# A change to a kernel

A Trainium2 kernel in raw Bass. Each change is traced through the code before it is run; then its result is given, and at the end why.

## The inputs

From the reference program:

~~~python
D_MODEL = 1024
BATCH = 1
SEQ = 256
DEPTH = 2
N_A_LAYERS = DEPTH // 2
RET_HEADS = D_MODEL // 256
RET_DK = 256
RET_DV = 512
RET_CHUNK = 128
ATT_HEADS = D_MODEL // 128
ATT_HD = 128
MOBA_BLOCK = 256
MOBA_TOPK = 3
MOBA_QCHUNK = 16
D_FF = 2816
N_EXPERTS = 8
MOE_TOP_K = 2
D_FF_EXPERT = 3584
ALPHA = (2 * DEPTH) ** 0.25
BETA = (8 * DEPTH) ** -0.25
LN_EPS = 1e-5
GN_EPS = 1e-6
NEG_INF = -1e30
kernel_name = 'hybrid_retnet_moba_yoco_moe'
_drawn_inputs = setup_inputs
def setup_inputs(seed: int = 0) -> dict:
    key = jax.random.key(seed)
    ks = jax.random.split(key, 16)
    D = D_MODEL
    n_a = N_A_LAYERS
    n_b = DEPTH - n_a
    n_dense = (DEPTH + 1) // 2
    n_moe = DEPTH // 2
    qk_w = RET_HEADS * RET_DK
    v_w = RET_HEADS * RET_DV
    def nrm(k, shape, scale):
        return jax.random.normal(k, shape, jnp.float32) * scale
    x = nrm(ks[0], (BATCH, SEQ, D), 1.0)
    ln_g = 1.0 + nrm(ks[1], (DEPTH, 2, D), 0.02)
    ln_b = nrm(ks[2], (DEPTH, 2, D), 0.02)
    col_scale = jnp.concatenate([jnp.ones((2 * qk_w,), jnp.float32),
                                 jnp.full((v_w,), BETA, jnp.float32),
                                 jnp.ones((v_w,), jnp.float32)])
    ret_w_in = nrm(ks[3], (n_a, D, 2 * qk_w + 2 * v_w), D ** -0.5) * col_scale
    ret_gn_g = 1.0 + nrm(ks[4], (n_a, v_w), 0.02)
    ret_gn_b = nrm(ks[5], (n_a, v_w), 0.02)
    ret_w_out = nrm(ks[6], (n_a, v_w, D), BETA * v_w ** -0.5)
    kv_scale = jnp.concatenate([jnp.ones((D,), jnp.float32), jnp.full((D,), BETA, jnp.float32)])
    kv_w = nrm(ks[7], (D, 2 * ATT_HEADS * ATT_HD), D ** -0.5) * kv_scale
    moba_w_q = nrm(ks[8], (n_b, D, ATT_HEADS * ATT_HD), D ** -0.5)
    moba_w_out = nrm(ks[9], (n_b, ATT_HEADS * ATT_HD, D), BETA * D ** -0.5)
    ffn_w_in = nrm(ks[10], (n_dense, D, 2 * D_FF), D ** -0.5)
    ffn_w_out = nrm(ks[11], (n_dense, D_FF, D), BETA * D_FF ** -0.5)
    moe_router = nrm(ks[12], (n_moe, D, N_EXPERTS), D ** -0.5)
    moe_w_in = nrm(ks[13], (n_moe, N_EXPERTS, D, 2 * D_FF_EXPERT), D ** -0.5)
    moe_w_out = nrm(ks[14], (n_moe, N_EXPERTS, D_FF_EXPERT, D), BETA * D_FF_EXPERT ** -0.5)
    return {'x': x, 'ln_g': ln_g, 'ln_b': ln_b,
            'ret_w_in': ret_w_in, 'ret_gn_g': ret_gn_g, 'ret_gn_b': ret_gn_b, 'ret_w_out': ret_w_out,
            'kv_w': kv_w, 'moba_w_q': moba_w_q, 'moba_w_out': moba_w_out,
            'ffn_w_in': ffn_w_in, 'ffn_w_out': ffn_w_out,
            'moe_router': moe_router, 'moe_w_in': moe_w_in, 'moe_w_out': moe_w_out}
def setup_inputs(seed=0):
    import zlib
    import numpy as np
    out = dict(_drawn_inputs(seed))
    spreads = {}
    factors = {'ret_gn_g': 7.605, 'ret_gn_b': 8.0}
    for name, (base, spread) in spreads.items():
        noise = np.random.default_rng([zlib.crc32(name.encode()), seed]).standard_normal(out[name].shape)
        drawn = base * np.exp(spread * noise) if base else spread * noise
        out[name] = __import__('jax').numpy.asarray(drawn.astype(out[name].dtype))
    for name, factor in factors.items():
        out[name] = (out[name] * factor).astype(out[name].dtype)
    return out
~~~

## The kernel

This version passes the check below. Parts that the changes do not touch are left out, as marked.

~~~python
import math
from contextlib import ExitStack
import concourse.bass as bass
import concourse.mybir as mybir
ALU = mybir.AluOpType
ACT = mybir.ActivationFunctionType
AX = mybir.AxisListType
F32 = mybir.dt.float32
F32R = mybir.dt.float32r
U32 = mybir.dt.uint32
I32 = mybir.dt.int32
P = 128
BANK = 512
RAW = 6
SPLIT = 3
AHEAD = 3
UNIT = 2048
PIECES = 4
WARM = (10, 12)
ROUTER_WARM = (12, 3, 6, 3)
ALIGN = 512
LN_EPS, GN_EPS = 1e-5, 1e-6
NEVER = 3e38
def build(nc, x, ln_g, ln_b, ret_w_in, ret_gn_g, ret_gn_b, ret_w_out, kv_w, moba_w_q, moba_w_out,
          ffn_w_in, ffn_w_out, moe_router, moe_w_in, moe_w_out, out):
    _, SEQ, D = x.shape
    T = SEQ // P
    KD = D // P
    DEPTH = ln_g.shape[0]
    ALPHA = (2 * DEPTH) ** 0.25
    RH = D // 256
    VW = ret_w_out.shape[1]
    DV = VW // RH
    RIN = ret_w_in.shape[2]
    AH = D // P
    FF = ffn_w_out.shape[1]
    FB = 256
    NFB = FF // FB
    EX = moe_router.shape[2]
    EFF = moe_w_out.shape[2]
    NEB = EFF // BANK
    assert T == 2 and KD == 8 and DV == BANK and NFB % 2 == 1 and EX == 8
    U_RET_IN = 0
    U_RET_OUT = U_RET_IN + RIN // BANK * 2
    U_FFN = U_RET_OUT + VW // P // 2
    U_KVQ = U_FFN + 3 * NFB
    U_ATT_OUT = U_KVQ + 3 * D // BANK * 2
    U_MOE = U_ATT_OUT + KD // 2
    MRAW = 8
    MSPLIT = 4
    JOB_UNITS = 42
    JOBS = EX
    W = 2 * BANK
    BLOCK_UNITS = [4, 4, 4, 2]
    BIG_STREAM = [(part, b, q) for part, b in (("gate", 0), ("up", 0), ("gate", 1), ("out", 0), ("up", 1), ("gate", 2),
                                               ("out", 1), ("up", 2), ("gate", 3), ("up", 3), ("out", 2), ("out", 3))
                  for q in range(BLOCK_UNITS[b])]
    assert EFF == 3 * W + BANK and len(BIG_STREAM) == JOB_UNITS and U_MOE % SPLIT == 0 and JOB_UNITS % RAW == 0
    HALF = P // 2
    POSITION = [0, 4, 1, 5, 2, 6, 3, 7]
    FIRST_SMALL = 4
    SMALL = [position >= FIRST_SMALL for position in POSITION]
    BIGS, SMALLS = SMALL.count(False), SMALL.count(True)
    FIRST_KEY = 1 << 14
    assert not SMALL[0] and SMALL[-1]
    BIG_SILU = {3: (0, 0), 4: (0, 1), 11: (1, 0), 12: (1, 1), 23: (2, 0), 24: (2, 1), 33: (3, 0)}
    BIG_MUL = {7: (0, 0), 8: (0, 1), 19: (1, 0), 20: (1, 1), 31: (2, 0), 32: (2, 1), 35: (3, 0)}
    BIG_TURN = {8: (0, 0), 10: (0, 1), 20: (1, 0), 22: (1, 1), 32: (2, 0), 34: (2, 1), 37: (3, 0)}
    BIG_LO = {9: (0, 0), 11: (0, 1), 21: (1, 0), 23: (1, 1), 33: (2, 0), 35: (2, 1), 38: (3, 0)}
    def units_of(j, part, b):
        return [(j, part, b, q) for q in range(BLOCK_UNITS[b])]
    LAST = len(BLOCK_UNITS) - 1
    STREAM, START = [], {}
    for phase in range(JOBS * (LAST + 1)):
        pair, b, j = phase // (2 * (LAST + 1)), phase // 2 % (LAST + 1), 2 * (phase // (2 * (LAST + 1))) + phase % 2
        START[j, b] = len(STREAM)
        if phase == JOBS * (LAST + 1) - 1:
            STREAM += units_of(j, "gate", b) + units_of(j, "up", b) + units_of(j - 1, "out", b)
            STREAM += units_of(j, "out", b - 1) + units_of(j, "out", b)
        else:
            before_out = [] if j < 2 and b == 0 else units_of(j, "out", b - 1) if b else units_of(j - 2, "out", LAST)
            STREAM += units_of(j, "gate", b) + before_out + units_of(j, "up", b)
    END = {(j, part, b): n for n, (j, part, b, q) in enumerate(STREAM)}
    assert len(STREAM) == len(set(STREAM)) == JOBS * JOB_UNITS
    BIG_BLOCKS = [(j, b) for j in range(0, JOBS, 2) for b in range(LAST + 1)]
    SMALL_BLOCKS = [(j + 1, b) for j, b in BIG_BLOCKS]
    BIG_HALVES = [(j, b, half) for j, b in BIG_BLOCKS for half in range(BLOCK_UNITS[b] // 2)]
    SILU_AT = {END[j, "gate", b] + half: (j, b, half) for j, b, half in BIG_HALVES}
    MUL_AT = {END[j, "up", b] + half: (j, b, half) for j, b, half in BIG_HALVES}
    TURN_AT = {END[j, "up", b] + 2 + half: (j, b, half) for j, b, half in BIG_HALVES}
    LO_AT = {END[j, "up", b] + 3 + half: (j, b, half) for j, b, half in BIG_HALVES}
# ... lines 92 to 98 stand in the diff
    SMALL_HI_AT = {END[j, "up", b] + 3: (j, b) for j, b in SMALL_BLOCKS}
    SMALL_LO_AT = {END[j, "up", b] + 5: (j, b) for j, b in SMALL_BLOCKS}
    GATHER_AT = {START[j, b] + i: (pair, k) for pair in range(1, JOBS // 2)
                 for k, (j, b, i) in enumerate([(2 * pair - 2, 1, 5), (2 * pair - 2, 1, 7), (2 * pair - 2, 1, 9),
                                                (2 * pair - 2, 2, 5), (2 * pair - 2, 2, 7), (2 * pair - 2, 2, 9),
                                                (2 * pair - 2, 3, 3), (2 * pair - 2, 3, 5)])}
    SEL_AT = {START[j - j % 2, 2] + 1 + 3 * (j % 2): j for j in range(JOBS)}
    Y_AT = {END[j, "out", LAST]: j for j in range(JOBS - 1)}
    SCATTER_AT = {END[j, "out", LAST] + (4 + 4 * t if j < JOBS - 2 else 3 + 3 * t): (j, t) for j in range(JOBS - 1) for t in range(T)}
    ADD_AT = {n + 1: jt for n, jt in SCATTER_AT.items()}
    FIRST_GATHER = 5
    assert len(GATHER_AT) == KD * (JOBS // 2 - 1) and max(ADD_AT) == len(STREAM) and max(SMALL_LO_AT) < len(STREAM)
    QK_DRAINED = 4 + RH
    DR_XT = [0, QK_DRAINED + RH, QK_DRAINED + RH + 4, QK_DRAINED + RH + 14]
    FILLED_XT = [0, 4, 8, 12]
    ret_in = ret_w_in.rearrange("a (k p) n -> p (a k) n", p=P)
    ret_out = ret_w_out.rearrange("a (k p) n -> p (a k) n", p=P)
    kv_in = kv_w.rearrange("(k p) n -> p k n", p=P)
    q_in = moba_w_q.rearrange("a (k p) n -> p (a k) n", p=P)
    att_out = moba_w_out.rearrange("a (k p) n -> p (a k) n", p=P)
    ffn_in = ffn_w_in.rearrange("a (k p) n -> p (a k) n", p=P)
    ffn_out = ffn_w_out.rearrange("a (k p) n -> p (a k) n", p=P)
    moe_in = moe_w_in.rearrange("a e (k p) n -> p (a e k) n", p=P)
    moe_out = moe_w_out.rearrange("a e (k p) n -> p (a e k) n", p=P)
    router_in = moe_router.rearrange("a (k p) n -> p (a k) n", p=P)
    x_rows = x.rearrange("b (t p) d -> p (b t) d", p=P)
    out_rows = out.rearrange("b (t p) d -> p (b t) d", p=P)
    KVQ_DRAINED = DR_XT[2] + 4
    LAST_SUM = [U_FFN - 1, U_KVQ - 1, U_MOE - 1]
    IN_SLOTS = 24
    QK_UNITS = 8
    ctx = ExitStack()
    with ctx:
        def sem(name):
            return ctx.enter_context(nc.semaphore(name))
        map_at = [(nc.sbuf_base + 31) // 32 * 32]
        def place(name, shape, dt=F32, at=None):
            size = (math.prod(shape[1:]) * 4 + 31) // 32 * 32
            line = ALIGN if size >= ALIGN else 32
            start = (map_at[0] + line - 1) // line * line if at is None else at
            assert start + size <= nc.sbuf_usable_end, name
            if at is None:
                map_at[0] = start + size
            return nc.alloc_sbuf_tensor_at(name, shape, dt, offset=start), start
        raw, _ = place("raw", [P, RAW, UNIT])
        whi, _ = place("whi", [P, SPLIT, UNIT], F32R)
        wlo, _ = place("wlo", [P, SPLIT, UNIT], F32R)
        h, _ = place("h", [P, T, D])
        xT_hi, xT_at = place("xT_hi", [P, KD, SEQ], F32R)
        xT_lo, _ = place("xT_lo", [P, KD, SEQ], F32R)
        xT, _ = place("xT", [P, KD, SEQ], at=xT_at)
        ident, _ = place("ident", [P, P])
        eps, _ = place("eps", [P, 2])
        row_sum, _ = place("row_sum", [P, T])
        neg_mean, _ = place("neg_mean", [P, T])
        square_sum, _ = place("square_sum", [P, T])
        std, _ = place("std", [P, T])
        spare, _ = place("spare", [P, 1])
        rstd, _ = place("rstd", [P, T])
        router, _ = place("router", [P, KD, EX])
        iota_expert, _ = place("iota_expert", [P, EX])
        area = map_at[0]
        qkT, _ = place("qkT", [P, 2 * KD, SEQ])
        zT_hi, zT_at = place("zT_hi", [P, VW // P, SEQ], F32R)
        vals, vals_at = place("vals", [P, RH, T, DV])
        zT_lo, _ = place("zT_lo", [P, VW // P, SEQ], F32R, at=vals_at)
        gated, _ = place("gated", [P, RH, T, DV])
        decay, _ = place("decay", [P, RH, SEQ])
        attT, _ = place("attT", [P, 2, 3 * P])
        gn, _ = place("gn", [P, 2, 2, DV])
        normed, _ = place("normed", [P, T, DV])
        gstats, _ = place("gstats", [P, T, 6])
        gmv, _ = place("gmv", [P, T, 2])
        gstd, _ = place("gstd", [P, T])
        grstd, _ = place("grstd", [P, T])
        map_at[0] = area
        ln_gb, ln_gb_at = place("ln_gb", [P, 2, D])
        ones, _ = place("ones", [P, P])
        before, _ = place("before", [P, P])
        iota_slot, _ = place("iota_slot", [P, P])
# ... lines 179 to 328 left out
        gate_summed = sem("gate_summed")
        small_silu = sem("small_silu")
# ... lines 331 to 370 left out
        MOE_UNITS = JOBS * JOB_UNITS
# ... lines 372 to 401 left out
        def blocks(j, b):
            return 4 * (j // 2) + b + 1
        def turn_bank(j, b, half):
            if j == 0 and b == 0:
                return 4 + half
            return 3 if b == LAST else 2 + half
# ... lines 408 to 411 left out
        def gT_small_of(j, b):
            return gT_last if (j, b) == (JOBS - 1, LAST) else gT_small
        GATHERS = gathers(JOBS // 2)
        BIG_COPIES = KD * (JOBS // 2 - 1)
        block = ctx.enter_context(nc.Block())
        @block.sync
        def _(sp):
# ... lines 419 to 478 left out
            with sp.If(more > 0):
                for p in range(JOBS):
# ... lines 481 to 491 left out
        def _(pool):
# ... lines 493 to 564 left out
            for pair in range(1, JOBS // 2):
# ... lines 566 to 570 left out
            pool.wait_ge(unit_used, U_MOE + END[JOBS - 2, "up", 1] + 1)
            load_ln(3)
        @block.scalar
        def _(act):
# ... lines 575 to 763 left out
            def copy_rows(n):
# ... lines 765 to 771 left out
                if n in UP_AT:
                    j, b = UP_AT[n]
                    moe_unit_done(n)
                    act.wait_ge(gate_turned, blocks(j, b))
# ... lines 776 to 778 left out
            def big_drains(n):
                if n in SILU_AT:
                    j, b, half = SILU_AT[n]
                    moe_unit_done(END[j, "gate", b])
                    if blocks(j, b) > 1:
                        act.wait_ge(up_turned, blocks(j, b) - 1)
# ... lines 785 to 789 left out
            def small_drains(n):
                if n in GATE_TURN_AT:
                    j, b = GATE_TURN_AT[n]
                    c = 2 * BLOCK_UNITS[b]
                    act.wait_ge(gate_turned, blocks(j, b))
                    if blocks(j, b) > 1:
                        act.wait_ge(small_lo, blocks(j, b) - 1)
                    nc.scalar.activation(act_small[:, 0:c * HALF].rearrange("p (c n) -> p c n", c=c),
                                         turned_gate()[:, 0:c, 1, :], ACT.Copy).then_inc(gate_half, 1)
                if n in SMALL_SILU_AT:
                    j, b = SMALL_SILU_AT[n]
                    w = BLOCK_UNITS[b] * P
                    act.wait_ge(gate_summed, blocks(j, b))
                    nc.scalar.activation(act_small[:, 0:w], act_small[:, 0:w], ACT.Silu).then_inc(small_silu, 1)
                if n in SMALL_HI_AT:
# ... lines 805 to 807 left out
                    act.wait_ge(small_mul, blocks(j, b))
# ... lines 809 to 857 left out
            with act.If(more > 0):
                with act.Fori(0, JOBS) as p:
# ... lines 860 to 863 left out
                    copy_selT(JOBS + p, 7)
# ... lines 865 to 883 left out
        def _(dve):
# ... lines 885 to 1190 left out
            def add_scattered(scatters, t, gate, row_sums=None, at=6):
                dve.wait_ge(scattered, scatters + t + 1)
                nc.vector.scalar_tensor_tensor(out=h[:, t, :], in0=ps[:, at:at + 2, :].rearrange("p b n -> p (b n)"),
                                               scalar=gate, in1=h[:, t, :],
# ... lines 1195 to 1200 left out
            def big_drains(n):
# ... lines 1202 to 1205 left out
                if n in MUL_AT:
                    j, b, half = MUL_AT[n]
                    dve.wait_ge(unit_used, U_MOE + END[j, "up", b] + 1)
                    dve.wait_ge(big_silu, 7 * (j // 2) + 2 * b + half + 1)
                    times_up(half)
            def small_drains(n):
                if n in SMALL_LO_AT:
# ... lines 1213 to 1215 left out
                    dve.wait_ge(small_hi, blocks(j, b))
                    lo_of(gT[:, 0:c, HALF:P], act_small[:, 0:c * HALF].rearrange("p (c n) -> p c n", c=c),
                          gT[:, 0:c, 0:HALF]).then_inc(small_lo, 1)
                if n in GATE_SUM_AT:
# ... lines 1220 to 1222 left out
                    dve.wait_ge(gate_half, blocks(j, b))
                    nc.vector.tensor_tensor(rows, rows, turned_gate()[:, 0:c, 0, :], ALU.add).then_inc(gate_summed, 1)
                if n in SMALL_MUL_AT:
                    j, b = SMALL_MUL_AT[n]
                    w = BLOCK_UNITS[b] * P
                    dve.wait_ge(small_silu, blocks(j, b))
                    dve.wait_ge(up_turned, blocks(j, b))
# ... lines 1230 to 1263 left out
            drain_y(JOBS - 1, 6, y_hi_last, y_lo_last)
            dve.wait_ge(over_ready, 1)
            more = dve.value_load(over[0:1, 0:1], min_val=0, max_val=1)
            with dve.If(more > 0):
                with dve.Fori(0, JOBS) as p:
                    for t in range(T):
                        add_scattered(T * (JOBS - 1) + T * p, t, gate_of[:, t, bass.ds(p, 1)])
                    dve.wait_ge(selT_done, JOBS + p)
# ... lines 1272 to 1287 left out
                    drain_y(JOBS + p, 4, y_hi_last, y_lo_last)
            jobs = JOBS * more
            for t in range(T):
                add_scattered(T * (JOBS - 1) + T * jobs, t, gate_of[:, t, bass.ds(jobs, 1)], row_sum[:, t:t + 1],
                              6 * (1 - t))
                dve.wait_ge(summed, T * (JOBS - 1) + T * jobs + t + 1)
# ... lines 1294 to 1297 left out
        def _(pe):
# ... lines 1299 to 1554 left out
                    pe.wait_ge(oT_lo_done, 1)
                    out_product(U_ATT_OUT, 0, *oT_chunks(0), True, False)
            pe.wait_ge(oT_lo_done, AH // 2 - 1)
            out_product_end(range(U_ATT_OUT + 1, U_MOE), [oT_chunks(i) for i in range(1, KD // 2)], 3,
                            (oT_lo_done, AH // 2))
            pe.wait_ge(router_landed, 16)
            pe.wait_ge(tables, 6)
            for t in range(T):
                if t == 1:
                    warm_up(ROUTER_WARM[0], 1)
                    transposes_x(3, t)
                    warm_up(ROUTER_WARM[1], 1)
                drained(DR_XT[3] + t + 1)
                for k in range(KD):
                    last = pe.matmul(ps[:, t, 0:EX], xT[:, k, t * P:(t + 1) * P], router[:, k, :],
                                     start=(k == 0), stop=(k == KD - 1), skip_group_check=True)
                last.then_inc(logit_done, 1)
            pe.wait_ge(member_ready, 1)
            pe.matmul(ps[:, 2, 0:EX], before[:, :], member[:, 0, :], start=True, stop=True).then_inc(rank_done, 1)
            pe.matmul(ps[:, 3, 0:EX], ones[:, :], member[:, 0, :], start=True, stop=False, skip_group_check=True)
            warm_up(ROUTER_WARM[2], 6)
            pe.wait_ge(member_ready, 2)
            pe.matmul(ps[:, 3, 0:EX], before[:, :], member[:, 1, :], start=False, stop=True,
                      skip_group_check=True).then_inc(rank_done, 1)
            def gather_step(k, dst, chosen, w):
                for s, src in enumerate((h_hi, h_lo)):
                    for t in range(T):
                        last = pe.matmul(dst[:, s * w:(s + 1) * w], src[:, t, k * P:(k + 1) * P], chosen[:, t, 0:w],
                                         start=(t == 0), stop=(t == T - 1))
                return last
            def gather_first_small():
                pe.wait_ge(sel_second, T)
                for k in range(KD):
                    last = gather_step(k, ps[:, 6 + k // 4, k % 4 * P:(k % 4 + 1) * P], sel[:, 0, :, P:2 * P], HALF)
                    if k % 4 == 3:
                        last.then_inc(gathered, 1)
            def gather_pair(n):
                pair, k = GATHER_AT[n]
                pe.wait_ge(big_silu, halves(2 * pair - 2, 1 + k // 3))
                if k == 0:
                    pe.wait_ge(sel_ready, 2 * T * pair)
                pe.wait_ge(small_copied, gathers(pair) + k)
                gather_step(k, ps[:, 1, :], sel[:, pair % 2], P + HALF).then_inc(gathered, 1)
            def turn_sel(chosen, at):
                for t in range(T):
                    last = pe.transpose(ps[:, at, t * P:(t + 1) * P], chosen[:, t, :].bitcast(F32), ident[:, :])
                last.then_inc(selT_done, 1)
            def scatter(t, chosen, hi, lo, at):
                for half in range(2):
                    n = slice(half * BANK, (half + 1) * BANK)
                    pe.matmul(ps[:, at + half, :], chosen[:, t * P:(t + 1) * P], hi[:, n], start=True, stop=False)
                    last = pe.matmul(ps[:, at + half, :], chosen[:, t * P:(t + 1) * P], lo[:, n],
                                     start=False, stop=True)
                last.then_inc(scattered, 1)
            def pieces(b, q):
                if b < 3:
                    return [(2 * q + c, half, c * W + half * BANK) for c in range(2) for half in range(2)]
                return [(4 * q + c, 0, c * BANK) for c in range(4)]
            def big_product(part, b, q, x, hi, lo):
                if part == "out":
                    for c in range(2):
                        for half in range(2):
                            w = slice((2 * c + half) * BANK, (2 * c + half + 1) * BANK)
                            last = passes(ps[:, 4 + half, :], gT_hi[:, 2 * q + c, :], gT_lo[:, 2 * q + c, :],
                                          hi[:, w], lo[:, w],
                                          b == 0 and q == 0 and c == 0, b == LAST and q == 1 and c == 1)
                else:
                    for k, half, col in pieces(b, q):
                        w = slice(col, col + BANK)
                        last = passes(ps[:, 2 * (part == "up") + half, :], x[:, k, 0, :], x[:, k, 1, :],
                                      hi[:, w], lo[:, w], k == 0, k == KD - 1)
                last.then_inc(unit_used, 1)
            def hidden_turn(half, at):
                for k in range(4):
                    last = pe.transpose(ps[:, at, k * P:(k + 1) * P],
                                        act4[:, half * BANK + k * P:half * BANK + (k + 1) * P], ident[:, :])
                last.then_inc(big_turned, 1)
            def big_unit(n):
                j, part, b, q = STREAM[n]
                if q == 0 and part == "gate":
# ... lines 1635 to 1641 stand in the diff
                if q == 0 and part == "up" and blocks(j, b) > 1:
                    pe.wait_ge(small_mul, blocks(j, b) - 1)
                    pe.wait_ge(up_copied, 7 * (j // 2) + 2 * b)
                    if b == 2:
                        pe.wait_ge(selT_ready, j + 2)
                if part == "out" and q % 2 == 0:
                    pe.wait_ge(big_lo, 7 * (j // 2) + 2 * b + q // 2 + 1)
                    if b == 0 and q == 0 and j > 0:
                        pe.wait_ge(summed, T * (j - 1))
                pe.wait_ge(lo_done, U_MOE + n + 1)
                big_product(part, b, q, xg_big[j // 2 % 2], *moe_split(n))
            def big_turn(n):
                if n in TURN_AT:
                    j, b, half = TURN_AT[n]
                    pe.wait_ge(big_mul, 7 * (j // 2) + 2 * b + half + 1)
                    hidden_turn(half, turn_bank(j, b, half))
            def both(dst, a, hi, lo, start, stop):
                pe.matmul(dst, a, hi, start=start, stop=False, skip_group_check=True)
                return pe.matmul(dst, a, lo, start=False, stop=stop, skip_group_check=True)
            def small_unit(n):
                j, part, b, q = STREAM[n]
                hi, lo = moe_split(n)
                if q == 0 and part == "gate":
                    pe.wait_ge(big_silu, halves(j, b))
                    if b == 0:
                        pe.wait_ge(small_copied, gathers(j // 2 + 1) if j > 1 else 2)
                    elif gathered_by(START[j, b]):
                        pe.wait_ge(small_copied, gathered_by(START[j, b]))
                if q == 0 and part == "up":
                    if b == LAST or j == 1 and b == 0:
                        pe.wait_ge(big_mul, halves(j, b))
                    else:
                        pe.wait_ge(big_lo, halves(j, b))
                if q == 0 and part == "out":
                    pe.wait_ge(small_lo, blocks(j, b))
                    if b == 0 and j > 1:
                        pe.wait_ge(summed, T * (j - 1))
                pe.wait_ge(lo_done, U_MOE + n + 1)
                if part == "out":
                    for c in range(2):
                        for half in range(2):
                            w = slice((2 * c + half) * BANK, (2 * c + half + 1) * BANK)
                            last = both(ps[:, 6 + half, :], gT_small_of(j, b)[:, 2 * q + c, :], hi[:, w], lo[:, w],
                                        b == 0 and q == 0 and c == 0, b == LAST and q == 1 and c == 1)
                else:
                    for k, half, col in pieces(b, q):
                        last = both(ps[:, 2 * (part == "up") + half, :], xg_small[j // 2 % 2][:, k, :],
                                    hi[:, col:col + BANK], lo[:, col:col + BANK], k == 0, k == KD - 1)
                last.then_inc(unit_used, 1)
            def turn_merged(rows, at, chunks):
                for c in range(chunks):
                    last = pe.matmul(ps[:, at, c * HALF:(c + 1) * HALF], rows[:, c * P:(c + 1) * P], merge[:, :],
                                     start=True, stop=True)
                return last
            def small_turn(n):
                if n in GATE_TURN_AT:
                    j, b = GATE_TURN_AT[n]
                    pe.wait_ge(gate_copied, halves(j, b))
                    for c in range(2 * BLOCK_UNITS[b]):
                        last = pe.transpose(ps[:, c // 4, c % 4 * P:(c % 4 + 1) * P], rows4[:, c * P:(c + 1) * P], ident[:, :])
                    last.then_inc(gate_turned, 1)
                if n in UP_TURN_AT:
                    j, b = UP_TURN_AT[n]
                    pe.wait_ge(up_copied, halves(j, b))
                    turn_merged(rows4, 2, 2 * BLOCK_UNITS[b]).then_inc(up_turned, 1)
            warm_up(ROUTER_WARM[3], 6)
            pe.wait_ge(h_split, T)
            pe.wait_ge(sel_first, T)
            for k in range(KD):
                last = gather_step(k, ps[:, 4 + k // 2, k % 2 * 2 * P:(k % 2 + 1) * 2 * P], sel[:, 0], P)
                if k % 2 == 1:
                    last.then_inc(gathered_first, 1)
            for t in range(T):
                last = pe.matmul(ps[:, 2, EX:2 * EX], ones[:, :], member[:, t, :], start=(t == 0), stop=(t == T - 1))
            last.then_inc(counted, 1)
            pe.wait_ge(moe_tables, 9)
            for n in range(MOE_UNITS):
                if n < 4:
                    pe.wait_ge((first_act, first_dve)[n % 2], n // 2 + 1)
                if n == 4:
# ... lines 1722 to 1748 left out
            with pe.If(more > 0):
                with pe.Fori(0, JOBS) as p:
                    pe.wait_ge(selT_ready, JOBS + p)
                    pe.wait_ge(y_lo_done, 2 * JOBS + 2 * p)
                    for t in range(T):
                        scatter(t, selT[1], y_hi_last, y_lo_last, 6)
                        pe.wait_ge(summed, T * (JOBS - 1) + t + 1 + T * p)
# ... lines 1756 to 1761 left out
                    for i in range(JOB_UNITS):
                        part, b, q = BIG_STREAM[i]
                        if q == 0 and part == "gate":
# ... lines 1765 to 1776 left out
            jobs = JOBS * more
            pe.wait_ge(y_lo_done, 2 * JOBS + 2 * jobs)
            pe.wait_ge(selT_ready, JOBS + jobs)
# ... lines 1780 to 1797 left out
~~~

## The check

Each version is built for the chip and then run in the instruction-level simulator with its race detector on. The run must end, and the outputs must be finite and agree with the reference within bounds. A version can fail by a data race, a semaphore race, a deadlock, NaN or inf, wrong values, a read of memory that it has not written, or a refusal by the build. The simulator fills memory that was never written with NaN and refuses most reads of bytes that still belong to an earlier tile.

## Change 1, to the kernel above

~~~diff
--- before.py
+++ after.py
@@ -92,7 +92,7 @@
     GATE_AT = {END[j, "gate", b]: (j, b) for j, b in SMALL_BLOCKS}
     GATE_TURN_AT = {END[j, "gate", b] + 2: (j, b) for j, b in SMALL_BLOCKS}
     GATE_SUM_AT = {END[j, "gate", b] + 3: (j, b) for j, b in SMALL_BLOCKS}
-    SMALL_SILU_AT = {END[j, "gate", b] + 4: (j, b) for j, b in SMALL_BLOCKS}
+    SMALL_SILU_AT = {END[j, "gate", b] + (4 if (j, b) == (JOBS - 1, LAST) else 6): (j, b) for j, b in SMALL_BLOCKS}
     UP_AT = {END[j, "up", b]: (j, b) for j, b in SMALL_BLOCKS}
     UP_TURN_AT = {END[j, "up", b] + 1: (j, b) for j, b in SMALL_BLOCKS}
     SMALL_MUL_AT = {END[j, "up", b] + 2: (j, b) for j, b in SMALL_BLOCKS}
@@ -1635,7 +1635,7 @@
                     if b == 0 and j > 0:
                         pe.wait_ge(big_copied, KD * (j // 2))
                     if blocks(j, b) > 1:
-                        pe.wait_ge(small_silu, blocks(j, b) - 1)
+                        pe.wait_ge(gate_summed, blocks(j, b) - 1)
                         pe.wait_ge(gate_copied, 7 * (j // 2) + 2 * b)
                     if gathered_by(START[j, b]):
                         pe.wait_ge(small_copied, gathered_by(START[j, b]))
~~~

### Trace

1. Hunks in order.
   - Hunk 1 changes the keys of `SMALL_SILU_AT`: the small-job Silu over `act_small` (ScalarE, increments `small_silu`) moves from `END gate + 4` to `+ 6`, except for block (7, 3). It touches `act_small` and `small_silu`.
   - Hunk 2 changes the PE wait before a big gate product (banks 0 and 1) from `small_silu >= blocks-1` to `gate_summed >= blocks-1`.

2. Which accesses did the old PE wait protect? `small_turn` transposes into `ps[:, c // 4, ...]`, banks 0 and 1. Two readers follow: ScalarE copies `turned_gate()[:, 0:c, 1, :]` into `act_small` and increments `gate_half`; VectorE does `tensor_tensor(rows, rows, turned_gate()[:, 0:c, 0, :], ALU.add).then_inc(gate_summed, 1)` after `dve.wait_ge(gate_half, blocks(j, b))`. The Silu has `act_small` as both input and output, so it reads no PSUM. `gate_summed = m` therefore follows both bank reads of block m. The increment sits on the reading instruction itself, which the Trainium skill (PSUM page) names as the completion signal. That closes banks 0 and 1.

3. Are the counts right? `blocks(j,b) = 4*(j//2)+b+1`. For big (0,1) the wait is `gate_summed >= 1`, and small (1,0) supplies 1. For (2,0) blocks is 5, the wait is 4, and small (1,3) supplies the fourth. For (6,3) blocks is 16, the wait is 15, and (7,2) supplies the fifteenth. VectorE alone increments it in the printed lines, once per small block, and it only rises. Each value has one meaning.

4. Distances from E = `END[j,"gate",b]` for small blocks:
   - (1,0): no out units, up ends at E+4. Up turn E+5, mul E+6, hi E+7, lo E+9.
   - (3,0), (5,0), (7,0): two out units, up ends E+6, mul E+8, hi E+9.
   - b = 1, 2: four out units, up ends E+8, mul E+10.
   - b = 3, not the last: four out, two up, up ends E+6, mul E+8.
   - (7,3): up ends E+2, mul E+4; the exception keeps Silu at E+4.

   Is Silu ever later than its consumer? The tightest of the moved ones is (1,0): Silu E+6, mul E+6, on different engines. Hi at E+7 is later in ScalarE's own order. An unexcepted (7,3) would have put Silu two steps after mul and after hi at E+5, a cycle; the condition excludes it.

5. Can (1,0) deadlock at E+6? VectorE waits there for `small_silu >= 1` and `up_turned >= 1`. The up turn is PE work at E+5 and needs `up_copied`, from the copy keyed to E+4. PE's unit E+5 is the first gate unit of (0,1), and it now waits on `gate_summed >= 1`, produced by VectorE at E+3. If ScalarE's split work at E+6 needs unit E+5 used, the old wait would have closed a cycle through Silu at E+6; the new one does not. The order of calls inside each engine's loop is left out, so the remaining slack cannot be shown completely. Big up of (0,1) at E+13 needs `small_mul >= 1`, already issued at E+6.

6. Is `act_small` overwritten or read wrongly in the longer window? Its next writer in the printed code is the next block's `gate_half` copy, behind `wait_ge(small_lo, blocks-1)`; lo follows hi, mul and Silu. Silu still waits `gate_summed`. VectorE multiplies only after `small_silu`, and hi waits `small_mul`. The up-row copy at E+4 (1,0) or E+6 now precedes or meets Silu; it feeds `rows4`. Whether that overlaps `act_small` in placement is left out. The passing order already keys both the up copy and the `gate_half` copy into `act_small` at E+2 for (7,3), before the up turn at E+3, so overlap would already spoil that block.

7. Did the dropped wait order anything else? PE's gate start keeps `gate_copied`, `small_copied` and `big_copied`. The up start keeps `small_mul` for turned bank 2 and `up_copied`. Bank 1 gathers run at START+5 or later (+3 for b=3) in big blocks, behind `big_silu` and this gate start, so the turned gate has been read by then. Next big Silu comes at that block's gate end: for (0,1), E+8, after small Silu at E+6; it waits `up_turned` itself.

8. Are keys in range and distinct? Each small block gives one key; consecutive blocks are farther apart than two units. (7,2) has key E+6, below its up end E+8, well inside the stream. All 16 increments of `small_silu` remain, in block order.

9. The riskiest new access is the big gate product over banks 0 and 1 while Silu is still pending; `dve.wait_ge(gate_half, blocks(j, b))` before the add that increments `gate_summed` closes it. The residual risk is a cycle at (1,0), E+6, in unprinted loop order; the printed waits show none. The forecast is a pass.

Verdict before the run: it passes the check (chance of passing: 90 in 100).

### Result

The version passed the check. It also gave the right result on a Trainium2 chip.

## Why change 1 passed

A near version deadlocked:

~~~text
DeadlockException: Deadlock detected!
simulate(): machine quiescent with 15 timeline(s) still parked — deadlock:
  Core 0: PE waits for ACT, ACT waits for PE.
  The program has branches, so an instruction said to be still to come may never run.
  Core 0: PE is stuck at I-12362 (EventSemaphore, just before kernel.py:1300): small_silu (Sem201) is 0 and must be >= 1. ACT I-5512 (Activation, kernel.py:803
~~~

From that version to this one:

~~~diff
--- before.py
+++ after.py
@@ -1636,5 +1636,5 @@
                         pe.wait_ge(big_copied, KD * (j // 2))
                     if blocks(j, b) > 1:
-                        pe.wait_ge(small_silu, blocks(j, b) - 1)
+                        pe.wait_ge(gate_summed, blocks(j, b) - 1)
                         pe.wait_ge(gate_copied, 7 * (j // 2) + 2 * b)
                     if gathered_by(START[j, b]):
~~~

The easiest break is block (1, 0), the only small block that has no out units between its gate and its up units and that a big block follows. With E = `END[1, "gate", 0]`, the four up units end at E+4, so `START[0, 1]` is E+5, while the Silu is now keyed E+6. Every other small block that a big block follows has that start at E+7 or E+9.

The near version kept `pe.wait_ge(small_silu, blocks(j, b) - 1)` at E+5. The message fits: PE parked with `small_silu` 0 and needing 1, the increment still to come from a ScalarE Activation, and ACT waiting for PE. ScalarE is likely held by a wait on PE's later work before it reaches E+6; that wait is not printed.

The new line, `pe.wait_ge(gate_summed, blocks(j, b) - 1)`, asks only for VectorE's add keyed E+3. It still guards banks 0 and 1: ScalarE's read of `turned_gate()` increments `gate_half`, and VectorE waits on that before its own read, which carries the `gate_summed` increment. The Silu reads and writes only `act_small`. The deciding rule comes from the code: PE needs the readers of those banks finished, not the later Silu. That an increment attached to an engine instruction fires on its completion comes from the Trainium skill's PSUM page.

The trace in hindsight. The forecast was right. Step 2 decided it: `gate_summed` follows both bank reads and the Silu touches no PSUM. Step 5 found the block, the E+5 against E+6 distance and the cycle that the old wait could close. The near run confirms the deadlock and PE's half of it; the printed message does not show which PE work ScalarE waited for.

Step 6 is false in "The up-row copy at E+4 (1,0) or E+6 now precedes or meets Silu": for b = 1 and 2 that copy is keyed E+8, as step 4's own distances give, and follows the Silu at E+6.

Steps 5 and 6 rested on left-out lines: the call order in each engine's loop and the placement of `rows4` against `act_small`. The pass settles both doubts for the simulator's check, and the chip run gave the right result.

To carry over. When a producer is moved later in a software-pipelined schedule, compare its new step with the first step at which another engine waits on it, at the block with the shortest stream. If that wait only guards a buffer, check that the replacement semaphore follows every reader of that buffer.
